# A change to a kernel

A Trainium2 kernel in Tile. Each change is traced through the code before it is run; then its result is given, and at the end why.

## The inputs

From the reference program:

~~~python
D_MODEL = 1024
BATCH = 1
SEQ = 256
DEPTH = 1
HEAD_DIM = 64
N_HEADS_MOBA = 8
N_HEADS_SB = 8
W_MOBA = N_HEADS_MOBA * HEAD_DIM
W_SB = N_HEADS_SB * HEAD_DIM
MOBA_BLOCK = 256
MOBA_TOPK = 3
Q_CHUNK = 128
PEER_HEADS = 8
PEER_NKEYS = 128
PEER_N_EXPERTS = PEER_NKEYS * PEER_NKEYS
PEER_QDIM = 256
PEER_HALF = PEER_QDIM // 2
PEER_TOPK = 16
PEER_TOK_CHUNK = 128
RMS_EPS = 1e-6
IN_SPLITS = [W_MOBA, W_MOBA, W_MOBA, W_SB, W_SB, W_SB, D_MODEL, D_MODEL]
IN_WIDTH = sum(IN_SPLITS)
DEPTH_2 = 2
GRID_W = 64
CTX_LEN = 256
N_MIXERS = 3
FFN_HIDDEN = -(-8 * D_MODEL // (3 * 256)) * 256
CONV_WIDTH = 3
MLA_HEADS = D_MODEL // 64
MLA_Q_LORA = 3 * D_MODEL // 4
MLA_KV_LORA = D_MODEL // 4
MLA_NOPE = 64
MLA_ROPE = 32
MLA_V = 64
DIFF_HEADS = 8
DIFF_HEAD_DIM = D_MODEL // (2 * DIFF_HEADS)
ROPE_THETA = 10000.0
NORM_EPS = 1e-6
Q_BLOCK = 128
_drawn_inputs = setup_inputs
def setup_inputs(seed=0):
    out = dict(first_inputs(seed))
    for name, value in second_inputs(seed + 1).items():
        if name != "x":
            out[name + "_2"] = value
    return out
def setup_inputs(seed=0):
    import zlib
    import numpy as np
    out = dict(_drawn_inputs(seed))
    spreads = {}
    factors = {'norm1_g': 3.566,
     'norm2_g': 2.682,
     'final_norm_g': 4.859,
     'ctx_2': 4.269,
     'norm_mix_g_2': 4.061,
     'norm_ffn_g_2': 19.633,
     'conv_b_2': 32.649,
     'mla_q_norm_g_2': 31.418,
     'mla_kv_norm_g_2': 42.054,
     'mla_qn_nope_g_2': 41.968,
     'mla_qn_rope_g_2': 64.0,
     'mla_kn_nope_g_2': 51.268,
     'mla_kn_rope_g_2': 52.587}
    for name, (base, spread) in spreads.items():
        noise = np.random.default_rng([zlib.crc32(name.encode()), seed]).standard_normal(out[name].shape)
        drawn = base * np.exp(spread * noise) if base else spread * noise
        out[name] = jnp.asarray(drawn.astype(out[name].dtype))
    for name, factor in factors.items():
        out[name] = (out[name] * factor).astype(out[name].dtype)
    return out
~~~

## The kernel

This version passes the check below. Parts that the changes do not touch are left out, as marked.

~~~python
from contextlib import ExitStack
import numpy as np
import concourse.bass as bass
import concourse.tile as tile
from concourse import mybir
from concourse._compat import with_exitstack
F32 = mybir.dt.float32
F32R = mybir.dt.float32r
F16 = mybir.dt.float16
U32 = mybir.dt.uint32
AF = mybir.ActivationFunctionType
ALU = mybir.AluOpType
# ... lines 13 to 15 left out
P = 128
D = 1024
T = 256
KC = D // P
# ... lines 20 to 23 left out
C_ID = 0
# ... lines 25 to 57 left out
class Stream:
    def __init__(self, tc, pool, nraw, nsplit):
        self.tc, self.nc, self.pool = tc, tc.nc, pool
        self.reqs, self.raw, self.parts = [], {}, {}
# ... lines 62 to 78 left out
        t = self.pool.tile([P, D], F32, tag="raw", name=f"raw{i}", bufs=self.nraw)
# ... lines 80 to 85 left out
        self.raw[i] = (t[:, :a * b], v)
# ... lines 87 to 90 left out
    def _split(self, i, eng=None):
# ... lines 92 to 98 left out
        flat, _ = self.raw.pop(i)
# ... lines 100 to 129 left out
def tile_kernel(ctx: ExitStack, tc: tile.TileContext, I, out, cst, dbg=None):
    nc = tc.nc
    V, S, G, TE = nc.vector, nc.scalar, nc.gpsimd, nc.tensor
# ... lines 133 to 135 left out
    const = ctx.enter_context(tc.tile_pool(name="const", bufs=1))
    wpool = ctx.enter_context(tc.tile_pool(name="wpool", bufs=1))
    psum = ctx.enter_context(tc.tile_pool(name="psum", bufs=1, space=PSUM))
    dram = ctx.enter_context(tc.tile_pool(name="scratch", bufs=1, space=DRAM))
    W = Stream(tc, wpool, 4, 3)
    cnt = [0]
    def acc():
        cnt[0] += 1
        return psum.tile([P, 512], F32, tag="ps", name=f"acc{cnt[0]}", bufs=8)
    def misc():
        cnt[0] += 1
        return psum.tile([P, 512], F32, tag="ps", name=f"misc{cnt[0]}", bufs=8)
    def uid(s):
        cnt[0] += 1
        return f"{s}{cnt[0]}"
    mm = TE.matmul
# ... lines 152 to 202 left out
        mm(ps, lh, rh, start=first, stop=False)
        mm(ps, lh, rl, start=False, stop=False)
        mm(ps, ll, rh, start=False, stop=last)
    def s_mode(nk, ncols, xh, xl, N, evac, grp=512, lead=None):
        pb = 512 // N
        every_one = [slice(0, N)]
        for g in range(0, ncols, grp):
            gc = min(grp, ncols - g)
            nt = gc // P
            banks = [acc() for _ in range(nt // pb)]
            ps = [banks[n // pb][:, (n % pb) * N:(n % pb + 1) * N] for n in range(nt)]
            per = max(1, D // gc)
            tiles = list(range(0, nk, per))
            groups = [([k], every_one) for k in tiles]
            if lead and g == 0:
                groups[:3] = [(tiles[:3], lead[0])]
            for ks, some in groups:
                parts = W.take(len(ks)) if len(ks) > 1 else [W.next()]
                for cs in some:
                    if cs is some[-1] and len(some) > 1:
                        lead[1]()
                    for k0, (hi, lo) in zip(ks, parts):
                        for k in range(k0, min(nk, k0 + per)):
                            for n in range(nt):
                                c = slice(n * P, (n + 1) * P)
                                first = k == 0 and n % pb == 0 and cs is some[0]
                                last = k == nk - 1 and n % pb == pb - 1
                                mm(ps[n][:, cs], hi[:, k - k0, c], xh[:, k, cs], start=first, stop=False)
                                mm(ps[n][:, cs], hi[:, k - k0, c], xl[:, k, cs], start=False, stop=False)
                                mm(ps[n][:, cs], lo[:, k - k0, c], xh[:, k, cs], start=False, stop=last)
                yield
            for n in range(nt):
                evac(g // P + n, ps[n])
    def m_mode(nk, ncols, xh, xl, tts, evac, tail=2, again=0):
# ... lines 237 to 239 left out
        ps = {(t, h): acc() for t in tts for h, _ in nh}
# ... lines 241 to 251 left out
        for group, some, end in work:
            parts = W.take(len(group))
            for t in some:
                ts = slice(t * P, (t + 1) * P)
# ... lines 256 to 267 left out
    def run(gen, bg=None, n=1):
        for _ in gen:
            if bg is not None:
                advance(bg, n)
# ... lines 272 to 280 left out
    def advance(bg, n):
        adv[0] += n
        while adv[0] >= 1:
            adv[0] -= 1
            next(bg, None)
# ... lines 286 to 310 left out
    def drain(bg):
        for _ in bg:
            pass
    ct = const.tile([P, 256], F32, name="ct")
    ident = ct[:, C_ID:C_ID + P]
# ... lines 316 to 320 left out
    silu_c = const.tile([P, 2, KC], F32, name="silu_c")
    moddr = [dram.tile([2, 6 * D], F32, name=f"moddr{i}") for i in range(2)]
    modc = [const.tile([P, 96], F32, name=f"modc{i}") for i in range(2)]
    scl = [const.tile([P, 4, KC], F32, name=f"scl{i}") for i in range(2)]
    hdr = dram.tile([T, D], F32, name="hdr")
# ... lines 326 to 328 left out
    def row(pool, src, tag, bufs=1):
        r = pool.tile([P, D], F32, tag=tag, name=uid(tag), bufs=bufs)
        nc.gpsimd.dma_start(r, src.partition_broadcast(P))
        return r
    def inv_rms(ss, n, pool):
        V.tensor_scalar(ss, ss, 1.0 / n, EPS, op0=ALU.mult, op1=ALU.add)
        G.tensor_tensor(ss, ss, mhalf[:, :ss.shape[1]], op=ALU.pow)
    def norm_rows(pool, x, tag, mul=None, width=D, bufs=2, into=None, room=None):
        y = pool.tile([P, room or width], F32, tag=tag, name=uid(tag), bufs=bufs)[:, :width]
        ss = pool.tile([P, 1], F32, tag=tag + "s", name=uid(tag + "s"), bufs=4)
        S.activation(y, x, AF.Square, accum_out=ss)
        inv_rms(ss, width, pool)
        into = y if into is None else into
        if mul is None:
            V.tensor_scalar(into, x, ss, None, op0=ALU.mult)
        else:
            V.scalar_tensor_tensor(into, x, ss, mul, op0=ALU.mult, op1=ALU.mult)
        return into
    def row_norm(N_, x, tag, mul=None, peer=False):
        ss = N_.tile([P, len(x), 2], F32, name=uid("nss"))
        def part(t, h, room):
            S.activation(room, x[t][:, h:h + 512], AF.Square, accum_out=ss[:, t, h // 512:h // 512 + 1])
        def finish(t, begin=True, end=True):
            s = ss[:, t, :]
            if begin:
                V.tensor_tensor(s[:, 0:1], s[:, 0:1], s[:, 1:2], op=ALU.add)
                inv_rms(s[:, 0:1], D, N_)
            if not end:
                return None
            y = N_.tile([P, D], F32, tag=tag, name=uid(tag), bufs=2)
            if mul is None:
                V.tensor_scalar(y, x[t], s[:, 0:1], None, op0=ALU.mult)
            else:
                views = [(y, x[t], mul)]
                if peer:
                    i, m = (z.rearrange("p (a k i) -> p a k i", k=KC, a=4) for z in (x[t], mul))
                    o = y.rearrange("p (k a i) -> p a k i", k=KC, a=4)
                    views = [(o[:, a], i[:, a], m[:, a]) for a in range(4)]
                for o, i, m in views:
                    V.scalar_tensor_tensor(o, i, s[:, 0:1], m, op0=ALU.mult, op1=ALU.mult)
            return y
        return part, finish
    def transpose_rows(xn, t, nk, hi, lo, scale=None):
        ts = slice(t * P, (t + 1) * P)
        for k0 in range(0, nk, 4):
            kn = min(4, nk - k0)
            ps = misc()
            for k in range(kn):
                TE.transpose(ps[:, k * P:(k + 1) * P], xn[:, (k0 + k) * P:(k0 + k + 1) * P], ident)
            if scale is None:
                W.split_to(hi[:, k0:k0 + kn, ts], lo[:, k0:k0 + kn, ts],
                           ps[:, :kn * P].rearrange("p (k t) -> p k t", k=kn))
                continue
            for k in range(kn):
# ... lines 383 to 428 stand in the diff
        yield
    keep = ctx.enter_context(tc.tile_pool(name="keep", bufs=1))
    x2h = keep.tile([P, KC, T], F32R, tag="k0", name="x2h")
    x2l = keep.tile([P, KC, T], F32R, tag="k1", name="x2l")
    with ExitStack() as pa:
        A = pa.enter_context(tc.tile_pool(name="blk1", bufs=1))
        xt = [A.tile([P, D], F32, name=f"xt{t}") for t in range(2)]
        g1 = A.tile([P, D], F32, tag="grow", name="g1")
        nc.sync.dma_start(xt[0], x_in[0:P])
        nc.sync.dma_start(g1, I["norm1_g"][0].partition_broadcast(P))
        nc.scalar.dma_start(ct, cst[:, 0:256])
        nc.sync.dma_start(xt[1], x_in[P:T])
        xh = A.tile([P, KC, T], F32R, name="xh")
        xl = A.tile([P, KC, T], F32R, name="xl")
        with tc.manual_schedule(engines={V.engine, S.engine, G.engine}):
            S.preload_act_table_set("silu_and_others")
            xn = [norm_rows(A, xt[t], "xn", g1) for t in range(2)]
            W.prime(1)
            transpose_rows(xn[0], 0, KC, xh, xl)
            transpose_rows(xn[1], 1, KC, xh, xl)
            W.prime(3)
        rows = A.tile([88, P], F32, name="rows")
        r0 = 0
        for v in (I["c_2"], I["c_ctx_2"].rearrange("(a n) -> a n", a=1), I["conv_k_2"][0], I["conv_b_2"],
                  I["mla_q_norm_g_2"], I["mla_kv_norm_g_2"], I["norm_mix_g_2"], I["norm_ffn_g_2"]):
            n = v.shape[0] * v.shape[1] // P
            nc.sync.dma_start(rows[r0:r0 + n], v.rearrange("a (k p) -> (a k) p", p=P))
            r0 += n
        dist = A.tile([P, 384], F32, name="dist")
        nc.sync.dma_start(dist, cst[:, C_DIST:C_DIST + 384])
        trm = A.tile([P, 2 * P], F32, name="trm")
        nc.sync.dma_start(trm, cst[:, C_TRI:C_TRI + 2 * P])
        tri, maskd = trm[:, :P], trm[:, P:]
        ones = A.tile([P, P], F32, name="ones")
        V.memset(ones, 1.0)
        def prepared():
            ps = misc()
# ... lines 466 to 472 stand in the diff
        gt = {n: A.tile([P, KC, T], F32, name="gt" + n) for n in "ab"}
        oh = {n: A.tile([P, 4, T], F32R, name="oh" + n) for n in "ab"}
        ol = {n: A.tile([P, 4, T], F32R, name="ol" + n) for n in "ab"}
        def out_heads(n, c, ps):
            W.split_to(oh[n][:, c, :], ol[n][:, c, :], ps)
        def pair_values(n, c, w):
            po = misc()
            for s in range(2):
                for h in (2 * c, 2 * c + 1):
                    pr, vs = slice(h % 2 * 64, h % 2 * 64 + 64), slice(h * 64, h * 64 + 64)
                    if s == 0:
                        mm(po[pr, :T], vv[n][:, 0, vs], w[h][:, :T], start=True, stop=False)
                    else:
                        mm(po[pr, P:T], vv[n][:, 1, vs], w[h][:, T:], start=False, stop=True)
            out_heads(n, c, po[:, :T])
        def moba():
            sc, pt, st = {}, {}, {}
            def score(h):
                pr, c = slice(h % 2 * 64, h % 2 * 64 + 64), h // 2
                ps = misc()
                mm(ps[:, :P], qk["qa"][pr, c, :P], qk["ka"][pr, c, :P], start=True, stop=True)
                mm(ps[:, P:384], qk["qa"][pr, c, P:], qk["ka"][pr, c, :], start=True, stop=True)
                sc[h] = A.tile([P, 384], F32, tag="sc", name=f"sc{h}", bufs=3)
                st[h] = A.tile([P, 4], F32, tag="st", name=f"st{h}", bufs=4)
                V.scalar_tensor_tensor(sc[h], dist, 2.0 ** -(h + 1), ps[:, :384], op0=ALU.mult, op1=ALU.add)
                for i, r in enumerate((slice(0, P), slice(P, 384))):
                    V.tensor_reduce(st[h][:, i:i + 1], sc[h][:, r], axis=AX.X, op=ALU.max, negate=True)
                    S.activation(sc[h][:, r], sc[h][:, r], AF.Exp, bias=st[h][:, i:i + 1],
                                 accum_out=st[h][:, 2 + i:3 + i])
                V.reciprocal(st[h][:, 2:4], st[h][:, 2:4])
                for i, r in enumerate((slice(0, P), slice(P, 384))):
                    V.tensor_scalar(sc[h][:, r], sc[h][:, r], st[h][:, 2 + i:3 + i], None, op0=ALU.mult)
            def turn(h):
                ps = misc()
                for i in range(3):
                    TE.transpose(ps[:, i * P:(i + 1) * P], sc[h][:, i * P:(i + 1) * P], ident)
                pt[h] = A.tile([P, 384], F32, tag="pt", name=f"pt{h}", bufs=3)
# ... lines 510 to 513 left out
            yield from pipe(8, (0, score), (2, values), (1, turn))
        def stick():
# ... lines 516 to 518 left out
            def score(h):
                pr, c = slice(h % 2 * 64, h % 2 * 64 + 64), h // 2
                z = misc()
                mm(z[:, :T], qk["kb"][pr, c, :P], qk["qb"][pr, c, :], start=True, stop=True)
                mm(z[:, T:384], qk["kb"][pr, c, P:], qk["qb"][pr, c, P:], start=True, stop=True)
                z = z[:, :384]
                L[h] = A.tile([P, 384], F32, tag="sbL", name=f"sbL{h}", bufs=4)
                nl[h] = A.tile([P, 384], F32, tag="sbn", name=f"sbn{h}", bufs=2)
                S.activation(L[h], z, AF.Abs)
                S.activation(L[h], L[h], AF.Exp, scale=-1.0)
                S.activation(L[h], L[h], AF.Ln, bias=1.0)
                V.scalar_tensor_tensor(nl[h], z, 0.0, L[h], op0=ALU.max, op1=ALU.add)
                V.scalar_tensor_tensor(L[h], z, 0.0, L[h], op0=ALU.min, op1=ALU.subtract)
                V.tensor_tensor(diag(nl[h]), diag(nl[h]), md, op=ALU.mult)
            def suffix(h):
                sf = misc()
                mm(sf[:, :T], tri, nl[h][:, :T], start=True, stop=False)
                mm(sf[:, P:T], ones, nl[h][:, T:], start=False, stop=True)
                mm(sf[:, T:384], tri, nl[h][:, T:], start=True, stop=True)
                V.tensor_tensor(L[h], L[h], sf[:, :384], op=ALU.subtract)
                S.activation(L[h], L[h], AF.Exp)
                V.tensor_tensor(diag(L[h]), diag(L[h]), md, op=ALU.mult)
# ... lines 541 to 543 left out
            yield from pipe(8, (0, score), (2, values), (1, suffix))
        def project(n, bg):
            for x in "qk":
                sc = 0.125 if x == "q" else 1.0
                run(s_mode(8, 512, xh, xl, T, lambda i, ps:
                           S.activation(qk[x + n][:, i, :], ps, AF.Copy, scale=sc)), bg)
            run(m_mode(8, 512, xh, xl, (0, 1), lambda t, h, ps: S.copy(vv[n][:, t, :], ps)), bg)
        project("a", bg)
        tc.keep_in_program_order(S.preload_act_table_set("natural_log_exp_and_others"))
        ga = moba()
        project("b", both_of(ga, bg))
        gb = stick()
        bgs = both_of(ga, gb, bg)
        for n in "ab":
            run(s_mode(8, 1024, xh, xl, T, lambda i, ps: S.copy(gt[n][:, i, :], ps)), bgs)
        drain(ga)
        drain(gb)
        for n in "ab":
            S.activation(gt[n], gt[n], AF.Sigmoid)
        for n in "ab":
            run(s_mode(4, 1024, oh[n], ol[n], T, lambda i, ps, n=n:
                       V.tensor_tensor(gt[n][:, i, :], gt[n][:, i, :], ps, op=ALU.mult)), bg)
        g2 = row(A, I["norm2_g"][0], "grow")
        mh = A.tile([P, KC, T], F32R, name="mh")
        ml = A.tile([P, KC, T], F32R, name="ml")
        for k in range(KC):
            G.tensor_tensor(gt["a"][:, k, :], gt["a"][:, k, :], gt["b"][:, k, :], op=ALU.add)
            W.split_to(mh[:, k, :], ml[:, k, :], gt["a"][:, k, :])
        square, finish = row_norm(A, xt, "xn", g2, peer=True)
        xn = []
        def e_mix(t, h, ps):
            V.tensor_tensor(xt[t][:, h:h + 512], xt[t][:, h:h + 512], ps, op=ALU.add)
            square(t, h, ps)
            if (t, h) == (1, 0):
                finish(0, end=False)
            if (t, h) == (1, 512):
                xn.append(finish(0, begin=False))
        with tc.manual_schedule(engines={V.engine, S.engine, G.engine}):
            run(m_mode(8, 1024, mh, ml, (0, 1), e_mix), bg)
            for t in range(2):
                nc.sync.dma_start(hdr[t * P:(t + 1) * P], xt[t])
            xn.append(finish(1))
            W.prime(1, G)
            for t in range(2):
                transpose_rows(xn[t], t, KC, x2h, x2l)
# ... lines 589 to 595 stand in the diff
            tc.keep_in_program_order(nc.gpsimd.dma_start(hg[nm], I[f"mla_{nm}_g_2"][0].partition_broadcast(P)))
        yield
        V.scalar_tensor_tensor(hg["qn_nope"], hg["qn_nope"], 96.0 ** -0.5, hg["kn_nope"], op0=ALU.mult, op1=ALU.mult)
        V.tensor_scalar(hg["qn_rope"], hg["qn_rope"], 96.0 ** -0.5, None, op0=ALU.mult)
        yield
    res = ctx.enter_context(tc.tile_pool(name="res", bufs=1))
    with ExitStack() as pp:
        B0 = pp.enter_context(tc.tile_pool(name="peer0", bufs=1))
        a0 = [res.tile([P, 32, T], F32, tag="x0", name="a00")]
        ixt = []
        def blocks(j):
            raw = W.next().rearrange("p e (k i) -> p e k i", k=KC)
            c = (5 if j < 64 else 6) * P
            tr = [(G, slice(0, c), B0.tile([P, 3 * T], F32, tag="g", name=f"ut{j}", bufs=3)[:, :c]),
                  (V, slice(c, D), misc()[:, :D - c])]
            for _, c, x in tr:
                V.transpose(x.rearrange("p (k e i) -> p e k i", e=4, i=32), raw[:, :, c.start // P:c.stop // P])
            return tr
        def parted(j, tr):
            hi = wpool.tile([P, D], F32R, tag="whi", name=f"uhi{j}", bufs=3)
            lo = wpool.tile([P, D], F32R, tag="wlo", name=f"ulo{j}", bufs=3)
            for _, c, x in tr:
                S.activation(hi[:, c], x, AF.Copy)
            for eng, c, x in tr:
                eng.tensor_tensor(lo[:, c], x, hi[:, c].bitcast(F32), op=ALU.subtract)
            return hi, lo
        def u_part(j0, trs, dst, bg, n):
            j1 = j0 + 64
            trs.append(blocks(j0 + 2))
            ahead = [parted(j, trs.pop(0)) for j in range(j0, j0 + 2)]
            for j in range(j0, j1):
                hi, lo = ahead.pop(0)
                if j + 2 < j1:
                    ahead.append(parted(j + 2, trs.pop(0)))
                if j + 3 < j1:
                    trs.append(blocks(j + 3))
                advance(bg, n)
                ps = acc()
                for d in range(KC):
                    c = slice(d * P, (d + 1) * P)
                    prods(ps[:, :T], hi[:, c], lo[:, c], x2h[:, d, :], x2l[:, d, :], d == 0, d == KC - 1)
# ... lines 637 to 640 left out
            drain(bg)
        with ExitStack() as pr_:
            R = pr_.enter_context(tc.tile_pool(name="route", bufs=1))
            room = res.tile([P, 32, P], F32, tag="x1", name="room")
            skT = room[:, 0:16]
            def sub_keys():
                src = I["peer_sub_keys"][0].rearrange("h p n c -> n (h p) c")
                def load(c):
                    skr = room[:, 16 + c:20 + c]
                    nc.scalar.dma_start(skr, src[:, c:c + 4])
                    return skr
                loads = [load(0), load(4)]
                yield
                yield
                for c in range(0, 16, 4):
                    skr = loads.pop(0)
                    ps = misc()
                    for e in range(4):
                        TE.transpose(ps[:, e * P:(e + 1) * P], skr[:, e, :], ident)
                    S.copy(skT[:, c:c + 4, :], ps.rearrange("p (a b) -> p a b", a=4))
                    if c < 8:
                        loads.append(load(c + 8))
# ... lines 663 to 666 left out
            def q_evac(i, ps):
# ... lines 668 to 670 left out
                if i % 4 == 3:
                    for t in range(2):
                        ps = misc()
                        for e in range(4):
                            mm(ps[:, e * P:(e + 1) * P], qh[i - 3 + e][:, t * P:(t + 1) * P], skT[:, i - 3 + e, :],
# ... lines 676 to 690 left out
            def tops(q):
                for e in range(4 * q, 4 * q + 4):
                    for t in range(2):
                        yield from best(top[t][:, e], ti[t][:, e], sco[t][:, e, :], e % 2)
            def routing():
# ... lines 696 to 698 left out
                for t in range(2):
# ... lines 700 to 752 left out
                    ts = slice(t * P, (t + 1) * P)
# ... lines 754 to 779 left out
            def chosen():
# ... lines 781 to 786 left out
                yield from routing()
            ways = chosen()
            ahead = []
            W.eng = V
            for i, _ in enumerate(s_mode(8, 2048, x2h, x2l, T, q_evac)):
                W.eng = V if i % 5 == 4 else G
                advance(ways, 2)
                if i >= 15:
                    W.limit = W.i + P
                    ahead.append(blocks(0))
            ahead.append(blocks(1))
# ... lines 798 to 804 left out
            a0.append(res.tile([P, 32, T], F32, tag="x1", name="a01"))
            u_part(0, ahead, a0, bgr, 1)
            ahead = [blocks(64), blocks(65)]
        B1 = pp.enter_context(tc.tile_pool(name="peer1", bufs=1))
        a1 = [B1.tile([P, 32, T], F32, name=f"a1{w}") for w in range(2)]
        def gates(half, dst, H):
            p1, p2, pg = {}, {}, {}
            def hot(i):
# ... lines 813 to 821 left out
                for w in range(2):
                    V.tensor_tensor(p2[i][w], e2, tokens(2 + w, 64), op=ALU.mult)
                V.tensor_tensor(p1[i], tokens(1, P), count(0, P), op=ALU.is_equal)
            def outer(i):
                pg[i] = misc()
                for e in range(8):
                    a, t = divmod(e, 4)
                    for w in range(2):
                        mm(pg[i][:, e * 64:(e + 1) * 64], p1[i][:, a, :, t], p2[i][w][:, a, :, t],
                           start=w == 0, stop=w == 1)
            def apply(i):
                for w in range(2):
                    d = dst[w][:, :, 8 * i:8 * i + 8]
                    V.scalar_tensor_tensor(d, pg[i].rearrange("p (t j) -> p j t", t=8)[:, 32 * w:32 * w + 32, :],
                                           1.0 / GS, d, op0=ALU.mult, op1=ALU.mult)
            yield from pipe(T // 8, (1, outer), (2, apply), (0, hot), fine=True)
        def v_part(j0, src, bg, n, tail=0):
            js = list(range(j0, j0 + 64))
            cut = len(js) - tail
            for group in [[j] for j in js[:cut]] + ([js[cut:]] if tail else []):
                parts = W.take(len(group))
                gs = []
                for j in group:
                    g = B0.tile([P, 3, T], F32R, tag="g", name=f"g{j}", bufs=3)
                    gh, gl = g[:, 0], g[:, 1]
                    W.split_to(gh, gl, src[(j - j0) // 32][:, (j - j0) % 32, :])
                    gs.append((gh, gl))
                for t in range(2):
                    ts = slice(t * P, (t + 1) * P)
                    for j, (vh, vl), (gh, gl) in zip(group, parts, gs):
                        for h in range(2):
                            hs = slice(h * 512, (h + 1) * 512)
                            mm(ov[t][h], gh[:, ts], vh[:, 0, hs], start=j == 0, stop=False)
                            mm(ov[t][h], gh[:, ts], vl[:, 0, hs], start=False, stop=False)
                        for h in range(2):
                            hs = slice(h * 512, (h + 1) * 512)
                            mm(ov[t][h], gl[:, ts], vh[:, 0, hs], start=False, stop=j == P - 1)
                advance(bg, n)
        with tc.tile_pool(name="hot", bufs=1) as H:
            bgg = gates(0, a0, H)
            u_part(64, ahead, a1, bgg, 1.7)
            ov = [[acc() for _ in range(2)] for _ in range(2)]
            hk = [keep.tile([P, 2, D], F32, tag=f"k{w}", name=f"hk{w}") for w in range(2)]
# ... lines 865 to 867 left out
                nc.gpsimd.dma_start(hx[t], hdr[t * P:(t + 1) * P])
            bgg = gates(1, a1, H)
            v_part(0, a0, bgg, 1.7)
            drain(bgg)
        pi.close()
        def new_act():
            a = res.tile([P, 2, KC, 2 * T], F32R, tag="x0", name=uid("act"))
            return a[:, 0], a[:, 1]
        def normed(w, N_):
            return [norm_rows(N_, hx[2 * w + t], "yn") for t in range(2)]
        def modulated(i, s, w, act, N_, xn=None, trs=2):
            ah, al = act
            xn = xn or normed(w, N_)
            cs = slice(w * T, (w + 1) * T)
            for k0 in range(0, KC, 2):
                ps = misc()
                for k in range(2):
                    for t in range(2):
                        TE.transpose(ps[:, k * T + t * P:k * T + (t + 1) * P],
                                     xn[t][:, (k0 + k) * P:(k0 + k + 1) * P], ident)
                a = N_.tile([P, 2, T], F32, tag="trs", name=uid("trs"), bufs=trs)
                for k in range(2):
                    o = w * 48 + 24 * s + k0 + k
                    S.activation(a[:, k, :], ps[:, k * T:(k + 1) * T], AF.Identity,
                                 scale=scl[i][:, 2 * w + s, k0 + k:k0 + k + 1], bias=modc[i][:, o:o + 1])
                V.tensor_copy(ah[:, k0:k0 + 2, cs], a)
# ... lines 894 to 901 stand in the diff
        nc.gpsimd.dma_start(g, src.partition_broadcast(P))
        return g
    def mod_gates(i, s, ws):
        return {w: gate_rows(moddr[i][w, (3 * s + 2) * D:(3 * s + 3) * D]) for w in ws}
    fg = gate_rows(I["final_norm_g"])
    for t in range(2):
        for h in range(2):
            hs = slice(h * 512, (h + 1) * 512)
            V.tensor_tensor(hx[t][:, hs], hx[t][:, hs], ov[t][h], op=ALU.add)
        norm_rows(BP, hx[t], "yn", fg, into=hx[t])
        dump(f"x1_{t}", hx[t])
    BOTH = [slice(T, 2 * T), slice(0, T)]
    def residual(g):
        def evac(t, h, ps):
            n = ps.shape[1]
            V.tensor_tensor(ps, ps, g[t // 2][:, h:h + n], op=ALU.mult)
            V.tensor_tensor(hx[t][:, h:h + n], hx[t][:, h:h + n], ps, op=ALU.add)
        return evac
    square, finish = row_norm(BP, hx, "yn")
    ALL = (2, 3, 0, 1)
    def ffn(i, ws, then, xn):
        N = T * len(ws)
        act = new_act()
        lead = None
        if len(ws) > 1:
            modulated(i, 1, ws[0], act, BP, xn)
            lead = (BOTH, lambda: modulated(i, 1, ws[1], act, BP, [finish(0), finish(1)]))
        else:
            modulated(i, 1, ws[0], act, BP, xn)
        ah, al = (x[:, :, :N] for x in act)
        g = mod_gates(i, 1, ws)
# ... lines 933 to 941 stand in the diff
                def e_gate(n, ps):
                    sl[n] = F.tile([P, N], F32, tag="sl", name=uid("sl"), bufs=4)
                    S.activation(sl[n], ps, AF.Silu)
                def e_up(n, ps):
# ... lines 946 to 954 stand in the diff
                    run(m_mode(22, 512, fh, fl, ALL, lambda t, _, ps: (ev(t, h, ps), square(t, h, ps)),
                               again=6 if h else 0), then if h else None)
# ... lines 957 to 963 stand in the diff
        bh, bl = bt[:, 0], bt[:, 1]
        zt, yt = {}, {}
        def e_c(n, ps):
            zt[n] = C.tile([P, 2 * T], F32, tag="zt", name=uid("zt"), bufs=5)
            S.copy(zt[n], ps)
        def e_u(n, ps, f):
            c = 4 * f + n
            z = zt[n]
            V.tensor_tensor(z, z, ps, op=ALU.mult)
            y = yt[n] = C.tile([P, 2 * T], F32, tag="yt", name=uid("yt"), bufs=5)
            S.activation(y, z, AF.Identity, scale=col(24 + c), bias=col(40 + c))
            zv, yv = (x.rearrange("p (w t) -> p w t", w=2) for x in (z, y))
            V.scalar_tensor_tensor(yv[:, :, 1:], zv[:, :, :T - 1], col(16 + c), yv[:, :, 1:],
                                   op0=ALU.mult, op1=ALU.add)
            V.scalar_tensor_tensor(yv[:, :, :T - 1], zv[:, :, 1:], col(32 + c), yv[:, :, :T - 1],
                                   op0=ALU.mult, op1=ALU.add)
        def e_b(n, ps, f):
            c = 4 * f + n
            V.tensor_tensor(yt[n], yt[n], ps, op=ALU.mult)
# ... lines 983 to 993 stand in the diff
            square(t, h, ps)
            if (t, h) == (3, 512):
                xn.extend([finish(2), finish(3)])
        for h in (0, 512):
            run(m_mode(8, 512, bh, bl, ALL, lambda t, _, ps: e_out(t, h, ps)))
    early = {}
    def context():
        for _ in range(9):
            yield
        early["act"] = new_act()
        xn = [finish(2), finish(3)]
        yield
        yield
        modulated(1, 0, 1, early["act"], BP, xn)
        yield
        yield
        run(m_mode(8, 288, *early["act"], (2, 3), lambda t, h, ps: early.update({t: ps})))
        yield
    ffn(0, (1, 0), context(), xn)
    act = early["act"]
    ah, al = act
    kvc = BP.tile([P, 2, 2, T], F32R, tag="gate", name="kvc", bufs=2)
    for t in (2, 3):
        xn = norm_rows(BP, early[t][:, :256], "yn", None, 256, room=D)
        transpose_rows(xn, t - 2, 2, kvc[:, 0], kvc[:, 1], lambda k: col(54 + k))
    xn_lat = [finish(0), finish(1)]
    g = mod_gates(1, 0, (0,))
    with ExitStack() as pm:
        M = pm.enter_context(tc.tile_pool(name="mla", bufs=1))
        kT = res.tile([96, 16, 2 * T], F32, tag="x1", name="kT")
        def squares(N_, x, ws, tag):
            n, w = x.shape[1], x.shape[2]
            sq = N_.tile([P, n, w], F32, tag=tag, name=uid(tag), bufs=2)
            ss = N_.tile([P, len(ws), n], F32, tag=tag + "s", name=uid(tag + "s"), bufs=5)
            S.activation(sq, x, AF.Square)
            for i, (a, b) in enumerate(ws):
                V.tensor_reduce(ss[:, i, :], sq[:, :, a:b], axis=AX.X, op=ALU.add)
                V.tensor_scalar(ss[:, i, :], ss[:, i, :], 1.0 / (b - a), EPS, op0=ALU.mult, op1=ALU.add)
            sf = ss.rearrange("p a n -> p (a n)")
            G.tensor_tensor(sf, sf, mhalf[:, :sf.shape[1]], op=ALU.pow)
            return ss
        def times(y, x, ss, eng=V):
            n, w = x.shape[1], x.shape[2]
            eng.tensor_tensor(y, x, ss[:, :, None].to_broadcast([P, n, w]), op=ALU.mult)
        def gain(x, g, eng=V):
            n, w = x.shape[1], x.shape[2]
            eng.tensor_tensor(x, x, g[:, None, :].to_broadcast([P, n, w]), op=ALU.mult)
        def swapped(y, x, s):
            y, x, s = (v.rearrange("p n (b c r) -> p n b c r", b=2, c=2) for v in (y, x, s))
            n = x.shape[1]
            for c in range(2):
                sc = s[:, :, :, c, :]
                sc = sc if n == 1 else sc.to_broadcast([P, n, 2, 8])
                V.tensor_tensor(y[:, :, :, c, :], x[:, :, :, 1 - c, :], sc, op=ALU.mult)
        def rotate(N_, x, n, cs):
            tmp = N_.tile([P, n, 32], F32, tag=f"rot{n}", name=uid("rot"), bufs=2)
            swapped(tmp, x, cs[:, 1:2, :])
            V.tensor_tensor(x, x, cs[:, 0:1, :].to_broadcast([P, n, 32]), op=ALU.mult)
            V.tensor_tensor(x, x, tmp, op=ALU.add)
        qrope = M.tile([P, 2, 2, 32], F32, name="qrope")
        def heads_t(x, dst, hg0, t):
            ps = misc()
            for e in range(4):
                TE.transpose(ps[:96, e * P:(e + 1) * P], x[:, e, :], ident)
            S.copy(dst[:, hg0:hg0 + 4, t * P:(t + 1) * P], ps[:96, :].rearrange("p (e t) -> p e t", e=4))
        vn = M.tile([P, 4, 16, 64], F32, name="vn")
        E = pm.enter_context(tc.tile_pool(name="mlae", bufs=1))
        with tc.tile_pool(name="mlap", bufs=1) as N_:
            kv = [N_.tile([P, 288], F32, name=f"kv{t}") for t in range(2)]
            kp = [E.tile([P, 1, 32], F32, name=f"kp{t}") for t in range(4)]
            kvh = N_.tile([P, 2, T], F32R, name="kvh")
            kvl = N_.tile([P, 2, T], F32R, name="kvl")
# ... lines 1066 to 1072 left out
            def latent(t):
                xn = norm_rows(N_, kv[t][:, :256], "kvn", None, 256)
# ... lines 1075 to 1079 left out
            def later(f, g):
                for q, h, lag in ((stages[1], g, 4), (stages[0], f, 2)):
                    q.append(h)
                    if len(q) > lag:
                        q.pop(0)()
            def e_k(t, ps, g):
                p4 = ps.rearrange("p (e c) -> p e c", e=4)
                x = E.tile([P, 4, 96], F32, tag="hd", name=uid("kh"), bufs=6)
                ss = squares(E, p4[:, :, :64], [(0, 64)], "sqk")
                S.copy(vn[:, t, 4 * g:4 * g + 4, :], p4[:, :, 64:])
                G.tensor_copy(x[:, :, 64:], kp[t].to_broadcast([P, 4, 32]))
                later(lambda: times(x[:, :, :64], p4[:, :, :64], ss[:, 0, :]),
                      lambda: heads_t(x, kT, 4 * g, t))
            def e_q(t, ps, g):
                p4 = ps.rearrange("p (e c) -> p e c", e=4)
                x = E.tile([P, 4, 96], F32, tag="hd", name=uid("qhd"), bufs=6)
                ss = squares(E, p4, [(0, 64), (64, 96)], "sqq")
                def scale():
                    times(x[:, :, :64], p4[:, :, :64], ss[:, 0, :])
                    times(x[:, :, 64:], p4[:, :, 64:], ss[:, 1, :])
                    gain(x[:, :, :64], hg["qn_nope"], G)
# ... lines 1101 to 1186 left out
        ev = residual(g)
# ... lines 1188 to 1221 left out
~~~

## The check

Each version is built for the chip and then run in the instruction-level simulator with its race detector on. The run must end, and the outputs must be finite and agree with the reference within bounds. A version can fail by a data race, a semaphore race, a deadlock, NaN or inf, wrong values, a read of memory that it has not written, or a refusal by the build. The simulator fills memory that was never written with NaN and refuses most reads of bytes that still belong to an earlier tile. Tile gives a tile its slot at its first write; tiles of one tag take their slots in the order in which the code first writes them, while other ready work may be reordered; a deadlock over slots is found when the kernel is built.

## Change 1, to the kernel above

~~~diff
--- before.py
+++ after.py
@@ -383,46 +383,68 @@
                 S.activation(hi[:, k0 + k, ts], ps[:, k * P:(k + 1) * P], AF.Copy, scale=scale(k0 + k))
                 V.scalar_tensor_tensor(lo[:, k0 + k, ts], ps[:, k * P:(k + 1) * P], scale(k0 + k),
                                        hi[:, k0 + k, ts].bitcast(F32), op0=ALU.mult, op1=ALU.subtract)
-    def modulation(i, A):
-        cc = A.tile([P, KC, 32], F32, tag="cc", name=f"cc{i}")
-        V.memset(cc, 0.0)
+    def modulation(i, b, raw, ahead, acc, room, sel, cc=None):
+        ws = (0, 1) if i == 0 or b == 0 else (0,)
+        own = KC - 3 if cc is not None else KC
+        def load(n):
+            k, h = divmod(n, 2)
+            r = raw(n)
+            nc.gpsimd.dma_start(r, I["mod_w_2"][i, k * P:(k + 1) * P, b * 2048 + h * D:b * 2048 + (h + 1) * D])
+            return r
+        V.memset(sel, 0.0)
         for w in range(2):
-            V.tensor_copy(cc[:, :, w], silu_c[:, w])
-        mb = [A.tile([P, 512], F32, tag="mb", name=f"mb{i}{b}", bufs=2) for b in range(3)]
-        for b in range(3):
-            G.memset(mb[b], 0.0)
-            bias = I["mod_b_2"][i, b * 2048:(b + 1) * 2048].rearrange("(q n) -> q n", q=4)
-            for who in range(2):
-                d = nc.gpsimd.dma_start(mb[b][who:P:32, :], bias)
-                if i == b == who == 0:
-                    tc.keep_in_program_order(d)
-            ps = misc()
-            for k in range(KC):
-                rr = []
-                for h in range(2):
-                    r = A.tile([P, D], F32, tag="mraw", name=f"mraw{i}{b}{k}{h}", bufs=3)
-                    q = nc.sync if i == b == 0 and k < 1 else (nc.gpsimd, nc.scalar)[i]
-                    d = q.dma_start(r, I["mod_w_2"][i, k * P:(k + 1) * P,
-                                                b * 2048 + h * D:b * 2048 + (h + 1) * D])
-                    if i == b == 0 and k < 3:
-                        tc.keep_in_program_order(d)
-                    rr.append(r)
-                for q in range(4):
-                    mm(ps[q * 32:q * 32 + 32, :], cc[:, k, :], rr[q // 2][:, q % 2 * 512:(q % 2 + 1) * 512],
-                       start=k == 0, stop=k == KC - 1, tile_position=(0, q * 32))
-                yield
-            V.tensor_tensor(mb[b], mb[b], ps, op=ALU.add)
-            for who in range(2):
-                nc.gpsimd.dma_start(moddr[i][who, b * 2048:(b + 1) * 2048].rearrange("(q n) -> q n", q=4),
-                                    mb[b][who:P:32, :])
+            V.memset(sel[:, w, w:w + 1], 1.0)
+        loads = [load(n) for n in range(ahead)]
+        sums = [acc(w) for w in ws]
+        for n in range(2 * own):
+            k, h = divmod(n, 2)
+            r = loads.pop(0)
+            hs = slice(h * D, (h + 1) * D)
+            for w in ws:
+                o, c = sums[w][:, hs], silu_c[:, w, k:k + 1]
+                if k == 0:
+                    V.tensor_scalar(o, r, c, None, op0=ALU.mult)
+                else:
+                    V.scalar_tensor_tensor(o, r, c, o, op0=ALU.mult, op1=ALU.add)
+            if n + ahead < 2 * KC:
+                loads.append(load(n + ahead))
             yield
-        mr = A.tile([96, P], F32, tag="mr", name=f"mr{i}")
-        nc.gpsimd.dma_start(mr, moddr[i].rearrange("w (r p) -> (w r) p", p=P))
+        mb, mr = room()
+        G.memset(mb, 0.0)
+        bias = I["mod_b_2"][i, b * 2048:(b + 1) * 2048].rearrange("(q n) -> q n", q=4)
+        for w in ws:
+            nc.gpsimd.dma_start(mb[w:P:32, :], bias)
         ps = misc()
-        TE.transpose(ps[:, :96], mr, ident[:96, :96])
-        V.tensor_copy(modc[i], ps[:, :96])
-        for w in range(2):
-            for s, gcol in ((0, 56 + 8 * i), (1, 72 + 8 * i)):
+        for k in range(own, KC):
+            rr = []
+            for h in range(2):
+                n = 2 * k + h
+                rr.append(loads.pop(0))
+                if n + ahead < 2 * KC:
+                    loads.append(load(n + ahead))
+            for q in range(4):
+                mm(ps[q * 32:q * 32 + 32, :], cc[:, k, :], rr[q // 2][:, q % 2 * 512:(q % 2 + 1) * 512],
+                   start=k == own, stop=False, tile_position=(0, q * 32))
+            yield
+        for w in ws:
+            for q in range(4):
+                mm(ps[q * 32:q * 32 + 32, :], sel[:, w], sums[w][:, q * 512:(q + 1) * 512],
+                   start=w == 0 and own == KC, stop=w == ws[-1], tile_position=(0, q * 32))
+        V.tensor_tensor(mb, mb, ps, op=ALU.add)
+        for w in ws:
+            rows = moddr[i][w, b * 2048:(b + 1) * 2048]
+            nc.gpsimd.dma_start(rows.rearrange("(q n) -> q n", q=4), mb[w:P:32, :])
+            nc.gpsimd.dma_start(mr[16 * w:16 * w + 16], rows.rearrange("(r p) -> r p", p=P))
+        yield
+        yield
+        n = 16 * len(ws)
+        ps = misc()
+        TE.transpose(ps[:, :n], mr[:n], ident[:n, :n])
+        V.tensor_copy(modc[i].rearrange("p (w b r) -> p w b r", w=2, b=3)[:, :len(ws), b],
+                      ps[:, :n].rearrange("p (w r) -> p w r", r=16))
+        if b != 1:
+            s, gcol = (0, 56 + 8 * i) if b == 0 else (1, 72 + 8 * i)
+            for w in ws:
                 o = w * 48 + (3 * s + 1) * 8
                 V.scalar_tensor_tensor(scl[i][:, 2 * w + s, :], modc[i][:, o:o + 8], 1.0,
                                        cols[:, gcol:gcol + 8], op0=ALU.add, op1=ALU.mult)
@@ -466,7 +488,7 @@
             tc.keep_in_program_order(TE.transpose(ps[:, :88], rows, ident[:88, :88]))
             V.tensor_copy(cols, ps[:, :88])
             S.activation(silu_c.rearrange("p w k -> p (w k)"), cols[:, 0:16], AF.Silu)
-            yield from modulation(0, A)
+            yield
         bg = every(1.9, prepared())
         qk = {n: A.tile([P, 4, T], F32, name="qk" + n) for n in ("qa", "ka", "qb", "kb")}
         vv = {n: A.tile([P, 2, 512], F32, name="vv" + n) for n in "ab"}
@@ -589,7 +611,16 @@
             W.prime(3)
         drain(bg)
     def second(M):
-        yield from modulation(1, M)
+        cc = M.tile([P, KC, 32], F32, name="cc")
+        V.memset(cc, 0.0)
+        for w in range(2):
+            V.tensor_copy(cc[:, :, w], silu_c[:, w])
+        sel = M.tile([P, 2, 32], F32, name="sel")
+        for b in (1, 2):
+            yield from modulation(0, b, lambda n: M.tile([P, D], F32, tag="mraw", name=uid("mraw"), bufs=4), 4,
+                                  lambda w: M.tile([P, 2048], F32, tag=f"ms{w}", name=uid("ms")),
+                                  lambda: (M.tile([P, 512], F32, tag="mb", name=uid("mb")),
+                                           M.tile([32, P], F32, tag="mr", name=uid("mr"))), sel, cc)
         tc.keep_in_program_order(
             nc.gpsimd.dma_start(rope, cst[:, C_ROPE:C_ROPE + P].rearrange("p (t a r) -> p t a r", t=2, a=2)))
         for nm in hg:
@@ -894,8 +925,18 @@
                 V.tensor_tensor(al[:, k0:k0 + 2, cs], a, ah[:, k0:k0 + 2, cs].bitcast(F32), op=ALU.subtract)
         with tc.tile_pool(name="cn", bufs=1) as N_:
             act = new_act()
-            modulated(0, 0, 1, act, N_, trs=1)
-            v_part(64, a1, iter(()), 0, tail=3)
+            mem = res.tile([P, 8, D], F32, tag="x1", name="mem")
+            flat = mem.rearrange("p a b -> p (a b)")
+            mods = modulation(0, 0, lambda n: mem[:, n % 3], 3, lambda w: flat[:, (3 + 2 * w) * D:(5 + 2 * w) * D],
+                              lambda: (mem[:, 7, :512], mem[:32, 7, 512:512 + P]),
+                              mem[:, 7, 640:704].rearrange("p (w n) -> p w n", w=2))
+            def then():
+                yield from mods
+                modulated(0, 0, 1, act, N_, trs=1)
+                yield
+            mods_then = then()
+            v_part(64, a1, mods_then, 0.4, tail=3)
+            drain(mods_then)
     BP = ctx.enter_context(tc.tile_pool(name="blk2", bufs=1))
     def gate_rows(src):
         g = BP.tile([P, D], F32, tag="gate", name=uid("gate"), bufs=2)
@@ -933,9 +974,24 @@
         nb = 8 if N == 512 else 16
         with tc.tile_pool(name=f"ffn{i}", bufs=1) as F:
             f0 = res.tile([P, 2, nb, N], F32R, tag="x1", name=f"f0{i}")
-            f1 = F.tile([P, 2, 22 - nb, N], F32R, name=f"f1{i}")
+            f1 = F.tile([P, 2, 16 - nb, N], F32R, name=f"f1{i}") if nb < 16 else None
+            f2 = []
             def part(w):
-                return lambda k, ts: f0[:, w, k, ts] if k < nb else f1[:, w, k - nb, ts]
+                def chunk(k, ts):
+                    if k >= 16 and not f2:
+                        f2.append(F.tile([P, 2, 6, N], F32R, tag="f2", name=f"f2{i}"))
+                    return f0[:, w, k, ts] if k < nb else f1[:, w, k - nb, ts] if k < 16 else f2[0][:, w, k - 16, ts]
+                return chunk
+            def rows():
+                mem = F.tile([P, 2, 3, D], F32, tag="f2", name="mem1")
+                sel = BP.tile([P, 512], F32, tag="trs", name="sel1", bufs=2)[:, :64].rearrange("p (w n) -> p w n", w=2)
+                for b in range(3):
+                    free = [mem[:, 0, 2], mem[:, 1, 2], mem[:, 1, 0], mem[:, 1, 1]][:2 if b == 0 else 4]
+                    mb = BP.tile([P, 512], F32, tag="trs", name=uid("mb"), bufs=2)
+                    yield from modulation(1, b, lambda n: free[n % len(free)], len(free),
+                                          lambda w: mem[:, w, :2].rearrange("p a b -> p (a b)"),
+                                          lambda: (mb, free[0][:32, :P]), sel)
+            bg = rows() if i == 0 else iter(())
             fh, fl = part(0), part(1)
             for g0, gc in FG:
                 sl = {}
@@ -946,9 +1002,11 @@
                     c = g0 // P + n
                     V.tensor_tensor(sl[n], sl[n], ps, op=ALU.mult)
                     W.split_to(fh(c, slice(0, N)), fl(c, slice(0, N)), sl[n])
-                run(s_mode(8, gc, ah, al, N, e_gate, lead=lead if g0 == 0 else None))
+                run(s_mode(8, gc, ah, al, N, e_gate, lead=lead if g0 == 0 else None), bg, 1.75)
                 W.pinned = False
-                run(s_mode(8, gc, ah, al, N, e_up))
+                if g0 >= 2048:
+                    drain(bg)
+                run(s_mode(8, gc, ah, al, N, e_up), bg, 1.75)
             ev = residual(g)
             if i == 0:
                 for h in (0, 512):
@@ -957,7 +1015,6 @@
             else:
                 run(m_mode(22, 1024, fh, fl, (0, 1), lambda t, h, ps: (ev(t, h, ps), then(t, h))))
     ah, al = act
-    g = mod_gates(0, 0, (1, 0))
     with tc.tile_pool(name="conv", bufs=1) as C, tc.tile_pool(name="mod", bufs=1) as M:
         bg = second(M)
         bt = res.tile([P, 2, KC, 2 * T], F32R, tag="x1", name="bt")
@@ -983,11 +1040,11 @@
             W.split_to(bh[:, c, :], bl[:, c, :], yt[n])
         for f in range(2):
             run(s_mode(8, 512, ah, al, 2 * T, e_c,
-                       lead=None if f else (BOTH, lambda: modulated(0, 0, 0, act, BP))), bg, 1.4)
-            run(s_mode(8, 512, ah, al, 2 * T, lambda n, ps: e_u(n, ps, f)), bg, 1.4)
-            run(s_mode(8, 512, ah, al, 2 * T, lambda n, ps: e_b(n, ps, f)), bg, 1.4)
+                       lead=None if f else (BOTH, lambda: modulated(0, 0, 0, act, BP))), bg, 1.7)
+            run(s_mode(8, 512, ah, al, 2 * T, lambda n, ps: e_u(n, ps, f)), bg, 1.7)
+            run(s_mode(8, 512, ah, al, 2 * T, lambda n, ps: e_b(n, ps, f)), bg, 1.7)
         drain(bg)
-        ev = residual(g)
+        ev = residual(mod_gates(0, 0, (1, 0)))
         xn = []
         def e_out(t, h, ps):
             ev(t, h, ps)
~~~

### Trace

1. The diff, in order.
- `modulation` is rewritten. Weight halves are multiplied on Vector into `sums`, reduced over partitions by `sel` matmuls, then given the bias, stored to `moddr`, reloaded into `mr` and transposed into one third of `modc[i]`. Optional `cc` matmuls cover k=5..7.
- `prepared` loses its modulation call.
- `second` runs i=0, b=1,2 from pool M: `mraw` bufs 4, `ms0`, `ms1`, `mb`, `mr`, `sel`, `cc`.
- The `cn` block runs i=0, b=0 inside `mem` (res tag x1), followed by `modulated`, as background of `v_part`.
- `ffn`: f1 shrinks, tag f2 is shared by `mem1` and chunks 16..21, and `rows()` runs i=1 with `trs` tiles.
- The `run` rates change, and `mod_gates(0, 0, (1, 0))` moves after `drain(bg)`.

2. Arithmetic of the vector path. For n=0,1 (k=0), `V.tensor_scalar(o, r, c...)` writes both halves of each sum; with own=8, n=2..15 accumulate in place. `c` is `silu_c[:, w, k:k+1]`, a legal [P,1] scalar, and every operand starts at partition 0. `sel[:, w]` is [P,32] with only column w equal to one, so the matmul puts the partition sum in row q*32+w and adds zero to the other 31 rows. All 128 rows of `ps` are written by q=0..3, so adding `ps` to the whole of `mb` reads no stale PSUM.

3. Accumulation flags. With own=8, w=0 has start=True and w=1 has start=False, in each quadrant. The Trainium skill (PSUM page) says that the start flag clears its bank only in the quadrants it writes, so q=1's start leaves q=0's bits. With own=5, k=5 starts, k=6,7 add, and both `sel` matmuls add. With ws=(0,), w=0 starts and stops. The groups are sound.

4. Indices. A third has 2048 columns, or 16 rows of 128. `modc` viewed as (w b r) gives 2*3*16 = 96. For b=0, columns 0..15 hold shift and scale s=0, and o=8 reads inside them. b=2 holds 32..47 and o=32 is inside. b=1 holds 16..31: gate 0 and shift 1. The context entries of layer 1 with b=1,2 are never written. Its consumers printed are `modulated(1, 0, 1, ...)`, which uses o=48..63 (b=0), and `mod_gates(1, 0, (0,))`. `ffn`'s context modulation at s=1 uses i=0. No unwritten entry is read in printed lines.

5. `mem` layout in `cn`. Rows 0..2 hold loads, 3..4 sum 0, 5..6 sum 1. Row 7 holds `mb` at 0..511, `mr` at 512..639 and `sel` at 640..703: disjoint. load(3) writes row 0 after both n=0 reads; load(15) writes row 0 after n=12. [P,8,D] is 32 KiB, as is `a01`. Is `a01` still in use? `v_part(0, a0...)` and its gates are written before, so tag x1 is free once those reads end. `bt` comes after `drain(mods_then)`.

6. Order of `scl[0]` and the first consumer. `v_part(64)` has 61 single groups and one of 3: 62 advances at 0.4, about 24 trips. mods yields 16+2 times plus once at its end; `then` calls `modulated` only after `yield from mods`, and the drain finishes the rest. PSUM: `ov` holds four banks, leaving four for `misc`. This closes.

7. Load-ahead with cc. At n=10, `loads.pop(0)` is followed by `loads.append(load(14))`, before the matmul that reads tile 10. `mraw` has four slots, held by 10, 11, 12 and 13. Is there a cycle? DMA 14 waits for the release of tile 10, whose reader is the k=5 matmul. That matmul needs tiles 10 and 11 (already loaded), `cc` (set at the start) and a PSUM bank. None of these needs tile 14. load(15) likewise waits on tile 11. At k=6, n+4=16 stops loading. The DMA and matmul issue from different engines, so the DMA can wait while the matmul runs. Work that shares the gpsimd queue could be held behind it; the k=5 matmul needs only an earlier bank, freed by conv evacuations whose weights come through `Stream`, and its DMA queue is in left-out lines. No manual schedule encloses this region in the printed code, so no cycle is shown.

8. The other M tags. `ms0`, `ms1`, `mb` and `mr` have one slot. For b=2 their first writes come after b=1's last matmul, store and transpose in code. `sel` is memset again after the old matmuls; the same tile orders that. M grows from about 17.5 KiB to about 36 KiB; with `zt` and `yt` at 20 KiB the conv phase holds 56 KiB, while the FFN's own f1, f2 and `sl` hold 64 KiB in the same place. Space closes.

9. FFN memory. `mem1` is 2*3*4 KiB = 24 KiB and f2 is 2*6*512*4 = 24 KiB. f2's first write is at c=16. The line `if g0 >= 2048: drain(bg)` precedes `e_up`, so `mem1` is finished. FG is left out; that its groups do not straddle chunk 16 rests on those lines. For b=0 the loads use `mem[:,0,2]` and `mem[:,1,2]`, and the sums use the two other pairs. For b=1,2 only sum 0 exists, so `mem[:,1,0]` and `mem[:,1,1]` are free. `mr` in `free[0]` is written after n=14 or n=12 was read. For i=1, nb=16 and f1=None is never indexed.

10. The `trs` tag, two slots. Could `sel1` and `mb` starve another user? The second `modulated` of the lead runs before s_mode's first yield, hence before `sel1`'s memset. Then `sel1` keeps one slot; `mb` of b=0, 1 and 2 are first written in turn after the previous one's store, through the other. The next `modulated` with BP is in `context()`, after the drain. Slots come from a free pool, so `mb` of b=1 does not have to take `sel1`'s slot.

11. DRAM order. `mr` is loaded from `rows` just after the store to the same bytes, on one queue. The DMA page says a shared queue does not order data, so a semaphore is required; `moddr` is a DRAM tile, so the dependency is tracked. The moved `mod_gates(0, 0, ...)` reads 2D..3D, written in b=1, after `drain(bg)`. FFN gates read 5D..6D, written in b=2. All have writers.

12. Weighing. Each new read has an earlier writer, and no certain fault was found. The riskiest access is the tile 14 load issued ahead of tile 10's matmul, closed by that matmul's independence from later loads. Next are the shared f2 slot, closed by `drain(bg)`, and the pinned `sel1`. The forecast is a pass, with residual doubt on slot scheduling.

Verdict before the run: it passes the check (chance of passing: 77 in 100).

### Result

The version passed the check. It also gave the right result on a Trainium2 chip.

## Why change 1 passed

A near version produced NaN or inf:

~~~text
NonfiniteError: moddr0_71 has 131072 nan elements, 100%
~~~

From that version to this one:

~~~diff
--- before.py
+++ after.py
@@ -1016,5 +1016,4 @@
                 run(m_mode(22, 1024, fh, fl, (0, 1), lambda t, h, ps: (ev(t, h, ps), then(t, h))))
     ah, al = act
-    g = mod_gates(0, 0, (1, 0))
     with tc.tile_pool(name="conv", bufs=1) as C, tc.tile_pool(name="mod", bufs=1) as M:
         bg = second(M)
@@ -1046,5 +1045,5 @@
             run(s_mode(8, 512, ah, al, 2 * T, lambda n, ps: e_b(n, ps, f)), bg, 1.7)
         drain(bg)
-        ev = residual(g)
+        ev = residual(mod_gates(0, 0, (1, 0)))
         xn = []
         def e_out(t, h, ps):
~~~

The layer 0 modulation used to be complete before the conv phase, through `yield from modulation(0, A)` in `prepared`. Now only b=0, columns 0 to 2047 of `moddr[0]`, is made before it. Columns 2048 to 6143 are written by `for b in (1, 2):` inside `second(M)`, a generator advanced during the conv matmuls. `mod_gates(0, 0, (1, 0))` reads `(3 * s + 2) * D` onward, columns 2048 to 3071, which b=1 stores.

The near version kept `g = mod_gates(0, 0, (1, 0))` ahead of `bg = second(M)`. Its gate DMA therefore came in the code before any store to those bytes. Tile orders a read behind earlier writes only, so nothing could make it wait for a later one. The simulator fills unwritten memory with NaN. The message names `moddr0_71` with 131072 NaN elements, 100%, which is 128 partitions times 1024 columns: one whole broadcast gate row. That all of it is NaN fits a row lying entirely outside b=0.

The passing version calls `residual(mod_gates(0, 0, (1, 0)))` after `drain(bg)`, so both stores precede the read in the code, and the tracked DRAM dependency makes the DMA wait. The deciding rule comes from the code's order and the checker's NaN fill. On a chip the near version would likely read stale DRAM there; not run.

The trace in hindsight. The forecast was right. Step 11 decided it: it gives columns 2D..3D, their writer b=1, and the read "after `drain(bg)`". Step 12 ranked other places as the riskiest, the tile 14 load first, and did not list this read.



Step 7 rested on left-out lines for the `Stream` queue, and step 9 on the unprinted `FG`. The pass settles for this build that no slot cycle exists over `mraw`, f2 or `trs`, and that the space fits. The chip run adds that the result is right there.

To carry over. When a precomputation that stores to DRAM is split into parts and some are moved into a background generator, match the column range of every later read to the part that writes it, and check that this part is drained before the read in code order.
